# A change to a kernel

A Trainium2 kernel in Tile. Each change is traced through the code before it is run; then its result is given, and at the end why.

## The inputs

From the reference program:

~~~python
D_MODEL = 1024
BATCH = 1
SEQ = 512
DEPTH = 2
HEAD_DIM = 64
DIFF_HEADS = 4
DIFF_VDIM = 2 * HEAD_DIM
SB_HEADS = 8
DIFF_WIDTH = DIFF_HEADS * DIFF_VDIM
SB_WIDTH = SB_HEADS * HEAD_DIM
MIX_WIDTH = DIFF_WIDTH + SB_WIDTH
DIFF_QK = DIFF_HEADS * 2 * HEAD_DIM
SB_QK = SB_HEADS * HEAD_DIM
IN_WIDTH = 2 * DIFF_QK + DIFF_WIDTH + 2 * SB_QK + SB_WIDTH
Q_BLOCK = 128
PEER_HEADS = 8
N_KEYS = 128
N_EXPERTS = N_KEYS * N_KEYS
PEER_TOPK = 16
HALF_Q = 128
QUERY_DIM = 2 * HALF_Q
TOKEN_CHUNK = 128
DEEPNORM_ALPHA = (2.0 * DEPTH) ** 0.25
DEEPNORM_BETA = (8.0 * DEPTH) ** -0.25
LN_EPS = 1e-5
RMS_EPS = 1e-5
kernel_name = "hymba_diff_stickbreak_peer_deepnorm"
_drawn_inputs = setup_inputs
def setup_inputs(seed: int = 0) -> dict:
    key = jax.random.key(seed)
    ks = jax.random.split(key, 16)
    f32 = jnp.float32
    beta = DEEPNORM_BETA
    col_scale = np.concatenate([np.ones(2 * DIFF_QK), np.full(DIFF_WIDTH, beta),
                                np.ones(2 * SB_QK), np.full(SB_WIDTH, beta)]).astype(np.float32)
    x = jax.random.normal(ks[0], (BATCH, SEQ, D_MODEL), f32)
    w_in = jax.random.normal(ks[1], (DEPTH, D_MODEL, IN_WIDTH), f32) * (D_MODEL ** -0.5) * jnp.asarray(col_scale)
    lam_q1 = 0.1 * jax.random.normal(ks[2], (DEPTH, HEAD_DIM), f32)
    lam_k1 = 0.1 * jax.random.normal(ks[3], (DEPTH, HEAD_DIM), f32)
    lam_q2 = 0.1 * jax.random.normal(ks[4], (DEPTH, HEAD_DIM), f32)
    lam_k2 = 0.1 * jax.random.normal(ks[5], (DEPTH, HEAD_DIM), f32)
    subln_g = 1.0 + 0.02 * jax.random.normal(ks[6], (DEPTH, DIFF_VDIM), f32)
    w_o = jax.random.normal(ks[7], (DEPTH, MIX_WIDTH, D_MODEL), f32) * (MIX_WIDTH ** -0.5) * beta
    ln1_g = 1.0 + 0.02 * jax.random.normal(ks[8], (DEPTH, D_MODEL), f32)
    ln1_b = 0.02 * jax.random.normal(ks[9], (DEPTH, D_MODEL), f32)
    w_query = jax.random.normal(ks[10], (DEPTH, D_MODEL, PEER_HEADS * QUERY_DIM), f32) * (D_MODEL ** -0.5)
    sub_keys = jax.random.normal(ks[11], (DEPTH, PEER_HEADS, 2, N_KEYS, HALF_Q), f32) * (HALF_Q ** -0.5)
    expert_u = jax.random.normal(ks[12], (DEPTH, N_EXPERTS, D_MODEL), f32) * (D_MODEL ** -0.5) * beta
    expert_v = jax.random.normal(ks[13], (DEPTH, N_EXPERTS, D_MODEL), f32) * beta
    ln2_g = 1.0 + 0.02 * jax.random.normal(ks[14], (DEPTH, D_MODEL), f32)
    ln2_b = 0.02 * jax.random.normal(ks[15], (DEPTH, D_MODEL), f32)
    return {"x": x, "w_in": w_in, "lam_q1": lam_q1, "lam_k1": lam_k1, "lam_q2": lam_q2,
            "lam_k2": lam_k2, "subln_g": subln_g, "w_o": w_o, "ln1_g": ln1_g, "ln1_b": ln1_b,
            "w_query": w_query, "sub_keys": sub_keys, "expert_u": expert_u, "expert_v": expert_v,
            "ln2_g": ln2_g, "ln2_b": ln2_b}
def setup_inputs(seed=0):
    import zlib
    import numpy as np
    out = dict(_drawn_inputs(seed))
    spreads = {}
    factors = {'lam_q2': 3.183, 'subln_g': 5.009}
    for name, (base, spread) in spreads.items():
        noise = np.random.default_rng([zlib.crc32(name.encode()), seed]).standard_normal(out[name].shape)
        drawn = base * np.exp(spread * noise) if base else spread * noise
        out[name] = __import__('jax').numpy.asarray(drawn.astype(out[name].dtype))
    for name, factor in factors.items():
        out[name] = (out[name] * factor).astype(out[name].dtype)
    return out
~~~

## The kernel

This version passes the check below.

~~~python
import math
from contextlib import ExitStack
import concourse.bass as bass
import concourse.tile as tile
from concourse import mybir
from concourse._compat import with_exitstack
from concourse.masks import make_identity
F32 = mybir.dt.float32
F32R = mybir.dt.float32r
BF16 = mybir.dt.bfloat16
I32 = mybir.dt.int32
U32 = mybir.dt.uint32
AF = mybir.ActivationFunctionType
ALU = mybir.AluOpType
AX = mybir.AxisListType
P = 128
D = 1024
S = 512
DC = D // P
DEPTH = 2
HD = 64
DH = 4
VD = 128
SH = 8
PH = 8
TOPK = 16
NSEL = PH * TOPK
ALPHA = (2.0 * DEPTH) ** 0.25
EPS = 1e-5
NEG = -1.0e30
SCALE = HD ** -0.5
SLOPES = [2.0 ** (-8.0 * (i + 1) / DH) for i in range(DH)]
ROWS = [(0, 1, 16), (1, 1, 8), (2, 1, 5), (3, 1, 4), (4, 1, 3), (5, 3, 2), (8, 8, 1)]
NCAND = sum(n * m for _, n, m in ROWS)
BLK_A = [0, 1]
BLK_B = [2, 3]
EC = 512
NEC = P * P // EC
GT = 32
HH = PH // 2
AHEAD = 7
TOK = [0, 1]
REACH = 8
AWAY = 6
NT = 4
NTG = len(BLK_B) * P // GT
class Traced:
    def __init__(self, eng, log):
        self.eng, self.log = eng, log
    def __getattr__(self, name):
        f = getattr(self.eng, name)
        if not callable(f):
            return f
        def call(*args, **kwargs):
            r = f(*args, **kwargs)
            ins = getattr(r, "ins", None)
            if ins is not None:
                self.log.append(ins)
            return r
        return call
class TracedCore:
    def __init__(self, nc):
        self.log = {}
        for n in ("tensor", "vector", "scalar", "gpsimd"):
            self.log[n] = []
            setattr(self, n, Traced(getattr(nc, n), self.log[n]))
        self.sync = nc.sync
@with_exitstack
def trunk(ctx: ExitStack, tc: tile.TileContext, x, w_in, lam, subln_g, w_o, ln1, ln2,
          w_query, keysT, u0, u1, v0, v1, ut, vd, out):
    core = tc.nc
    nc = TracedCore(core)
    ur, vr = [u0, u1], [v0, v1]
    const = ctx.enter_context(tc.tile_pool(name="const", bufs=1))
    prm = ctx.enter_context(tc.tile_pool(name="prm", bufs=2))
    stp = ctx.enter_context(tc.tile_pool(name="stp", bufs=4))
    t4p = ctx.enter_context(tc.tile_pool(name="t4p", bufs=18))
    hap = ctx.enter_context(tc.tile_pool(name="hap", bufs=3))
    lnp = ctx.enter_context(tc.tile_pool(name="lnp", bufs=2))
    gat = ctx.enter_context(tc.tile_pool(name="gat", bufs=6))
    d2p = ctx.enter_context(tc.tile_pool(name="d2p", bufs=17))
    sel = ctx.enter_context(tc.tile_pool(name="sel", bufs=2))
    sml = ctx.enter_context(tc.tile_pool(name="sml", bufs=6))
    psp = ctx.enter_context(tc.tile_pool(name="psp", bufs=8, space=bass.MemoryType.PSUM))
    drm = ctx.enter_context(tc.tile_pool(name="drm", bufs=1, space=bass.MemoryType.DRAM))
    def rows(ap, n):
        return bass.AP(tensor=ap.tensor, offset=ap.offset, ap=[[0, P], [1, n]])
    def psum():
        return psp.tile([P, 512], F32, name="ps")
    def st_tile(dt=F32):
        return stp.tile([P, 4, 512], dt, name="st")
    def t4(dt=F32):
        return t4p.tile([P, D], dt, name="t4")
    def a2(dt=F32):
        return d2p.tile([P, 512], dt, name="d2")
    def a2h():
        return d2p.tile([P, 1024], BF16, name="d2")
    def fold(t, k):
        return t.rearrange("p (a b) -> p a b", a=k)
    free = {"PE": 0.0, "DVE": 0.0, "ACT": 0.0, "POOL": 0.0, "DMA": 0.0}
    slack = {"PE": 0.0, "DVE": 0.0, "ACT": 0.0, "POOL": 2.0, "DMA": 10.0}
    done, clock, threads = {}, [0.0], []
    def cost(lat=0.0, soft="", **engines):
        return lat, engines, soft
    def pick(**engines):
        eng = min(engines, key=lambda e: free[e] + engines[e])
        free[eng] += engines[eng]
        return eng
    def spawn(gen, lead):
        threads.append({"gen": gen, "lead": lead, "ready": clock[0], "at": clock[0], "next": None})
    marks = {n: [] for n in nc.log}
    nosync = mybir.DependencyInfo(mybir.DependencyClass.NoSync, mybir.DependencyReason.DATA)
    def bound(start):
        for n, log in nc.log.items():
            m = marks[n]
            while len(m) > 1 and m[1][0] <= start - REACH:
                m.pop(0)
            if log and m and m[0][0] <= start - REACH:
                for ins in log:
                    tc.add_manual_dep(ins, m[0][1], nosync, reason="plan")
            if log:
                m.append((start, log[-1].name))
                log.clear()
    def run_threads():
        def advance(th):
            th["next"] = next(th["gen"], StopIteration)
            bound(th["at"])
            if th["next"] is StopIteration:
                threads.remove(th)
        while threads:
            ready = []
            for th in list(threads):
                if th["next"] is None:
                    clock[0] = th["ready"]
                    advance(th)
                while isinstance(th["next"], str) and th["next"] in done:
                    th["ready"] = clock[0] = max(th["ready"], done[th["next"]])
                    advance(th)
                if th["next"] is StopIteration or isinstance(th["next"], str):
                    continue
                lat, engines, soft = th["next"]
                start = max([th["ready"]] + [free[e] - slack[e] for e in engines if e != soft])
                ready.append((start, th))
            first = min(t for t, _ in ready) + 5
            start, th = min((x for x in ready if x[0] <= first), key=lambda x: x[1]["ready"] - x[1]["lead"])
            lat, engines, soft = th["next"]
            th["at"] = start
            for e, c in engines.items():
                free[e] = max(free[e], start) + c
            tc.cur_priority = 100000 + int(10 * start)
            th["ready"] = start + (lat or max([c for e, c in engines.items() if e != "DMA"]))
            clock[0] = max([th["ready"]] + [free[e] for e in engines if e != "DMA"])
            advance(th)
    ident = const.tile([P, P], F32, name="ident")
    make_identity(core, ident)
    ndist = const.tile([P, S], F32, name="ndist")
    nc.gpsimd.iota(ndist, pattern=[[1, S]], base=P - S, channel_multiplier=-1,
                   allow_small_or_imprecise_dtypes=True)
    nc.gpsimd.affine_select(out=ndist, in_=ndist, pattern=[[-1, S]],
                            compare_op=ALU.is_ge, fill=NEG, base=S - P, channel_multiplier=1)
    mask_s = const.tile([P, P], F32, name="mask_s")
    nc.vector.memset(mask_s, 1.0)
    nc.gpsimd.affine_select(out=mask_s, in_=mask_s, pattern=[[-1, P]],
                            compare_op=ALU.is_gt, fill=0.0, base=0, channel_multiplier=1)
    neg_s = const.tile([P, P], F32, name="neg_s")
    nc.vector.memset(neg_s, 0.0)
    nc.gpsimd.affine_select(out=neg_s, in_=neg_s, pattern=[[-1, P]],
                            compare_op=ALU.is_gt, fill=NEG, base=0, channel_multiplier=1)
    one = const.tile([P, 1], F32, name="one")
    nc.vector.memset(one, 1.0)
    iota_c = const.tile([P, NCAND, TOPK], BF16, name="iota_c")
    nc.gpsimd.iota(iota_c, pattern=[[1, NCAND], [0, TOPK]], base=0, channel_multiplier=0,
                   allow_small_or_imprecise_dtypes=True)
    iota_b = const.tile([P, P], F32, name="iota_b")
    nc.gpsimd.iota(iota_b, pattern=[[1, P]], base=0, channel_multiplier=0,
                   allow_small_or_imprecise_dtypes=True)
    wins = [const.tile([P, 32 * 32], F32, name=f"win{n}") for n in range(2)] if TOK else []
    for w in wins:
        nc.vector.memset(w, 0.0)
    mhalf = const.tile([P, DH], F32, name="mhalf")
    nc.vector.memset(mhalf, -0.5)
    hs = {}
    on_chip = set()
    for b in range(S // P):
        hs[b] = x[b * P:(b + 1) * P, :]
    hdram = {(l, k, b): drm.tile([P, D], F32, name=f"hd{l}{k}{b}")
             for l in range(DEPTH) for k in range(2) for b in BLK_B}
    gdram = [drm.tile([P, NTG, P, GT], F32, name=f"gd{l}") for l in range(DEPTH)]
    def load_h(b):
        if b in on_chip:
            return hs[b]
        t = hap.tile([P, D], F32, name="ha") if b in BLK_A else t4()
        nc.sync.dma_start(t, hs[b])
        if b in BLK_A:
            hs[b] = t
            on_chip.add(b)
        return t
    def transpose8(dst, src):
        for a in range(2):
            pt = psum()
            for c in range(4):
                nc.tensor.transpose(pt[:, c * P:(c + 1) * P], src[:, (4 * a + c) * P:(4 * a + c + 1) * P], ident)
            nc.scalar.copy(dst[:, 4 * a:4 * a + 4, :].rearrange("p c t -> p (c t)"), pt)
    def layer_norm(r, gb, a=""):
        yield cost(lat=3.0, DVE=1.4)
        st = sml.tile([P, 2, 6], F32, name=a + "ln_st", bufs=2)
        for i in range(2):
            nc.vector.bn_stats(out=st[:, i, :], in_=r[:, i * 512:(i + 1) * 512])
        mv = sml.tile([P, 2], F32, name=a + "ln_mv", bufs=2)
        nc.vector.bn_aggr(out=mv, in_=st)
        ve = sml.tile([P, 1], F32, name=a + "ln_ve", bufs=2)
        nc.vector.tensor_scalar_add(ve, mv[:, 1:2], EPS)
        rs = sml.tile([P, 1], F32, name=a + "ln_rs", bufs=2)
        nc.gpsimd.tensor_tensor(rs, ve, mhalf[:, 0:1], op=ALU.pow)
        yield cost(lat=3.2, DVE=2.9)
        nc.vector.tensor_scalar(r, r, mv[:, 0:1], rs, op0=ALU.subtract, op1=ALU.mult)
        nc.vector.tensor_mul(r, r, gb[0])
        nc.vector.tensor_add(r, r, gb[1])
    def ln_params(src, l, pool=None):
        gb = [(pool or lnp).tile([P, D], F32, name="row" if pool else "ln") for _ in range(2)]
        for n in range(2):
            nc.sync.dma_start(gb[n], rows(src[l, n], D))
        return gb
    LP = {}
    def layer_params(l):
        p = {}
        lamt = a2()[:, :4 * HD].rearrange("p (a b) -> p a b", a=4)
        nc.sync.dma_start(lamt.rearrange("p a b -> p (a b)"), rows(lam[l], 4 * HD))
        tmp = a2()
        s2 = sml.tile([P, 2], F32, name="lam_s")
        for i in range(2):
            nc.vector.scalar_tensor_tensor(tmp[:, :HD], lamt[:, 2 * i, :], 1.0, lamt[:, 2 * i + 1, :],
                                           op0=ALU.mult, op1=ALU.mult, accum_out=s2[:, i:i + 1])
        e2 = sml.tile([P, 2], F32, name="lam_e")
        nc.scalar.activation(e2, s2, AF.Exp)
        li = 0.8 - 0.6 * math.exp(-0.3 * l)
        p["nlam"] = prm.tile([P, 1], F32, name="nlam")
        nc.vector.scalar_tensor_tensor(p["nlam"], e2[:, 1:2], -li, e2[:, 0:1],
                                       op0=ALU.add, op1=ALU.subtract)
        p["sub_g"] = prm.tile([P, VD], F32, name="sub_g")
        nc.sync.dma_start(p["sub_g"], rows(subln_g[l], VD))
        nc.vector.tensor_scalar_mul(p["sub_g"], p["sub_g"], 1.0 - li)
        LP[l] = p
    def w_chunk(src, n):
        ts = []
        for a in range(2):
            t = st_tile()
            nc.sync.dma_start(t.rearrange("p c f -> p (c f)"), src[n, a])
            ts.append(t)
        return lambda c, s: ts[c // 4][:, c % 4, s]
    ALL = slice(0, 512)
    KV, SC, HT, HQ = {}, {}, {}, {}
    def pipeline(items, stages, skew, c):
        n = len(items)
        state = [None] * n
        for i in range(n + skew[-1]):
            yield c
            for k, stage in sorted(zip(skew, stages), key=lambda x: -x[0]):
                if 0 <= i - k < n:
                    state[i - k] = stage(items[i - k], state[i - k])
    def attention(l, b, q, mixT):
        kv = (b + 1) * P
        pr = LP[l]
        o_sb = fold(t4()[:, :512], DH)
        def scores(h, _):
            mx = sml.tile([P, 2], F32, name="mx")
            sm = sml.tile([P, 2], F32, name="smx")
            nmx = sml.tile([P, 2], F32, name="nmx")
            if 2 * kv <= 512:
                t = a2()
                t0 = [t[:, :kv], t[:, kv:2 * kv]]
            else:
                t0 = [a2()[:, :kv] for _ in range(2)]
            for m in range(2):
                sc = psum()
                r = slice(m * HD, (m + 1) * HD)
                for sb in range(b + 1):
                    nc.tensor.matmul(sc[:, sb * P:(sb + 1) * P], lhsT=q[r, h, :],
                                     rhs=KV[l, sb][0][r, h, :], start=True, stop=True)
                nc.vector.tensor_tensor_reduce(out=t0[m], in0=sc[:, :kv],
                                               in1=ndist[:, S - kv:], op0=ALU.add, op1=ALU.max,
                                               scale=1.0, scalar=-3.0e38, accum_out=mx[:, m:m + 1])
            nc.vector.tensor_scalar_mul(nmx, mx, -SLOPES[h])
            for m in range(2):
                nc.scalar.activation(t0[m], t0[m], AF.Exp, scale=SLOPES[h], bias=nmx[:, m:m + 1],
                                     accum_out=sm[:, m:m + 1])
            return t0, sm
        def weights(h, st):
            t0, sm = st
            rc = sml.tile([P, 2], F32, name="rc")
            nc.vector.reciprocal(rc, sm)
            nc.vector.tensor_mul(rc[:, 1:2], rc[:, 1:2], pr["nlam"])
            dg = sml.tile([P, 2, P], F32, name="dg", bufs=3)
            for m in range(2):
                nc.vector.tensor_scalar_mul(dg[:, m, :], ident, rc[:, m:m + 1])
            return t0, dg
        def combine(h, st):
            t0, dg = st
            aT = psum()
            for sb in range(b + 1):
                for m in range(2):
                    nc.tensor.matmul(aT[:, sb * P:(sb + 1) * P], lhsT=t0[m][:, sb * P:(sb + 1) * P],
                                     rhs=dg[:, m, :], start=(m == 0), stop=(m == 1))
            nc.scalar.copy(t0[0], aT[:, :kv])
            return t0[0]
        def values(h, aT):
            o_ps = psum()
            for sb in range(b + 1):
                nc.tensor.matmul(o_ps[:, :VD], lhsT=aT[:, sb * P:(sb + 1) * P],
                                 rhs=KV[l, sb][1][:, 0, h * VD:(h + 1) * VD],
                                 start=(sb == 0), stop=(sb == b))
            nc.scalar.copy(o_sb[:, h, :], o_ps[:, :VD])
        per = max(1, 512 // kv)
        def sb_scores(pair, _):
            res = []
            for heads in pair:
                z, e = psum(), a2()
                w = kv * len(heads)
                for i, hd in enumerate(heads):
                    g, j = divmod(hd, 2)
                    r = slice(j * HD, (j + 1) * HD)
                    for sb in range(b + 1):
                        nc.tensor.matmul(z[:, i * kv + sb * P:i * kv + (sb + 1) * P], lhsT=q[r, 4 + g, :],
                                         rhs=KV[l, sb][0][r, 4 + g, :], start=True, stop=True)
                nc.scalar.activation(e[:, :w], z[:, :w], AF.Abs)
                nc.scalar.activation(e[:, :w], e[:, :w], AF.Exp, scale=-1.0)
                res.append((heads, z, e, w))
            return res
        def sb_logs(pair, st):
            for heads, z, e, w in st:
                nc.scalar.activation(e[:, :w], e[:, :w], AF.Ln, bias=1.0)
            return st
        def sb_sums(pair, st):
            for heads, z, e, w in st:
                n = len(heads)
                diag = e[:, :w].rearrange("p (n k) -> p n k", n=n)[:, :, kv - P:]
                nc.vector.scalar_tensor_tensor(e[:, :w], z[:, :w], 0.0, e[:, :w], op0=ALU.max, op1=ALU.add)
                nc.vector.tensor_tensor(diag, diag, mask_s.unsqueeze(1).to_broadcast([P, n, P]), op=ALU.mult)
                for i in range(n):
                    er = e[:, i * kv:(i + 1) * kv][:, ::-1]
                    nc.vector.tensor_tensor_scan(out=er, data0=one.to_broadcast([P, kv]), data1=er,
                                                 initial=0.0, op0=ALU.mult, op1=ALU.add)
                nc.vector.tensor_sub(e[:, :w], z[:, :w], e[:, :w])
                nc.vector.tensor_tensor(diag, diag, neg_s.unsqueeze(1).to_broadcast([P, n, P]), op=ALU.add)
            return st
        def sb_weights(pair, st):
            for heads, z, e, w in st:
                nc.scalar.activation(e[:, :w], e[:, :w], AF.Exp)
            return st
        def sb_turn(pair, st):
            for heads, z, e, w in st:
                wT = psum()
                for c in range(0, w, P):
                    nc.tensor.transpose(wT[:, c:c + P], e[:, c:c + P], ident)
                nc.scalar.copy(e[:, :w], wT[:, :w])
            return st
        def sb_values(pair, st):
            for heads, z, e, w in st:
                oT = psum()
                for i, hd in enumerate(heads):
                    g, j = divmod(hd, 2)
                    for sb in range(b + 1):
                        nc.tensor.matmul(oT[j * HD:(j + 1) * HD, i * P:(i + 1) * P],
                                         lhsT=KV[l, sb][1][:, 1, hd * HD:(hd + 1) * HD],
                                         rhs=e[:, i * kv + sb * P:i * kv + (sb + 1) * P],
                                         start=(sb == 0), stop=(sb == b))
                g, j = divmod(heads[0], 2)
                r = slice(j * HD, (j + 1) * HD)
                nc.scalar.copy(mixT[r, DH + g:DH + g + len(heads), :],
                               oT[r, :len(heads) * P].rearrange("p (n t) -> p n t", t=P))
        f = kv / 512
        for_diff = cost(lat=3.0, PE=(b + 1) * 0.86, DVE=1.2 * f + 0.7, ACT=1.6 * f + 0.6)
        yield from pipeline(list(range(DH)), (scores, weights, combine, values), (0, 1, 2, 3), for_diff)
        done[f"diff {l} {b}"] = clock[0]
        yield f"sb {l} {b}"
        yield cost(lat=4.0, DVE=1.8)
        ss = sml.tile([P, DH], F32, name="ss")
        junk = a2()
        for h in range(DH):
            nc.vector.scalar_tensor_tensor(junk[:, :VD], o_sb[:, h, :], 1.0, o_sb[:, h, :], op0=ALU.mult,
                                           op1=ALU.mult, accum_out=ss[:, h:h + 1])
        nc.vector.tensor_scalar(ss, ss, 1.0 / VD, EPS, op0=ALU.mult, op1=ALU.add)
        rms = sml.tile([P, DH], F32, name="rms")
        nc.gpsimd.tensor_tensor(rms, ss, mhalf, op=ALU.pow)
        units = [list(range(i + j, i + j + 2 * per, 2)) for i in range(0, SH, 2 * per) for j in range(2)]
        g = kv * per / 512
        pairs = [units[i:i + 2] for i in range(0, len(units), 2)]
        n = len(pairs)
        for_sb = cost(lat=4.0, PE=(b + 1) * per * 1.2 * n / (n + 3), DVE=(3.8 * g + per) * n / (n + 3),
                      ACT=(5 * g + 0.6 + 2.6) * n / (n + 3))
        yield from pipeline(pairs, (sb_scores, sb_logs, sb_sums, sb_weights, sb_turn, sb_values),
                            (0, 0, 0, 1, 2, 3) if b == 0 else (0, 0, 1, 2, 2, 3), for_sb)
        yield cost(lat=2.0, DVE=0.8, PE=0.9, ACT=0.5)
        for h in range(DH):
            nc.vector.scalar_tensor_tensor(o_sb[:, h, :], o_sb[:, h, :], rms[:, h:h + 1], pr["sub_g"],
                                           op0=ALU.mult, op1=ALU.mult)
        dT = psum()
        for h in range(DH):
            nc.tensor.transpose(dT[:, h * P:(h + 1) * P], o_sb[:, h, :], ident)
        nc.scalar.copy(mixT[:, 0:DH, :].rearrange("p c t -> p (c t)"), dT)
    def mixer(l, blks, order, tails):
        hq = {}
        for b in blks:
            if l > 0:
                yield f"h {l} {b}"
            yield cost(lat=1.0, PE=1.8, ACT=1.0)
            h = load_h(b)
            hq[b] = [fold(t4(), DC)]
            transpose8(hq[b][0], h)
            KV[l, b] = (fold(t4(), 2 * DH), fold(t4(), 2))
        for n, key in ((1, "dk"), (2, "dv"), (0, "dq"), (4, "sk"), (5, "sv"), (3, "sq")):
            o = int(key[0] == "s")
            for b in blks:
                yield cost(PE=6.9, ACT=0.5, **({"DMA": 5.8} if b == blks[0] else {}))
                if b == blks[0]:
                    w = w_chunk(w_in[l], n)
                hT = hq[b][0]
                if key == "dq":
                    hq[b].append(fold(t4(), DC))
                ps = psum()
                if key[1] == "v":
                    for c in range(DC):
                        nc.tensor.matmul(ps, lhsT=hT[:, c, :], rhs=w(c, ALL),
                                         start=(c == 0), stop=(c == DC - 1))
                    nc.scalar.copy(KV[l, b][1][:, o, :], ps)
                else:
                    for f in range(4):
                        for c in range(DC):
                            nc.tensor.matmul(ps[:, f * P:(f + 1) * P], lhsT=w(c, slice(f * P, (f + 1) * P)),
                                             rhs=hT[:, c, :], start=(c == 0), stop=(c == DC - 1))
                    if key[1] == "k":
                        nc.scalar.copy(KV[l, b][0][:, 4 * o:4 * o + 4, :].rearrange("p a b -> p (a b)"), ps)
                    else:
                        for f in range(4):
                            nc.scalar.activation(hq[b][1][:, 4 * o + f, :], ps[:, f * P:(f + 1) * P], AF.Copy,
                                                 scale=SCALE if o else SCALE / SLOPES[f])
            if key in ("dq", "sq"):
                for b in blks:
                    done[("d %d %d" if o == 0 else "sb %d %d") % (l, b)] = clock[0]
            if key == "dq":
                for b, after in order:
                    spawn(heads(l, b, after, hq[b]), 50.0 if (l, b) == (0, 0) else 4.0)
                for tail in tails:
                    spawn(mixer_out(l, tail, hq), 50.0 if (l, tail[0]) == (0, 0) else 4.0)
    def heads(l, b, after, hq):
        if after:
            yield after
        yield from attention(l, b, hq[1], hq[0])
        done[f"mixed {l} {b}"] = clock[0]
    def mixer_out(l, tail, hq):
        r = {}
        for b in tail:
            yield f"mixed {l} {b}"
        for n in range(2):
            for b in tail:
                yield cost(PE=6.9, DVE=0.6, **({"DMA": 5.8} if b == tail[0] else {}))
                if b == tail[0]:
                    w = w_chunk(w_o[l], n)
                if n == 0:
                    r[b] = load_h(b)
                mo = psum()
                for c in range(DC):
                    nc.tensor.matmul(mo, lhsT=hq[b][0][:, c, :], rhs=w(c, ALL),
                                     start=(c == 0), stop=(c == DC - 1))
                rn = r[b][:, n * 512:(n + 1) * 512]
                nc.vector.scalar_tensor_tensor(rn, rn, ALPHA, mo, op0=ALU.mult, op1=ALU.add)
        gb = ln_params(ln1, l)
        for b in tail:
            yield from layer_norm(r[b], gb)
            yield cost(lat=2.0, PE=1.8, ACT=1.0)
            transpose8(hq[b][0], r[b])
            if b in BLK_B:
                hs[b] = hdram[l, 0, b]
                nc.sync.dma_start(hs[b], r[b])
        for n in range(4):
            for b in tail:
                yield cost(PE=7.8, ACT=1.0, **({"DMA": 6.1} if b == tail[0] else {}))
                if b == tail[0]:
                    w = w_chunk(w_query[l], n)
                    keys = fold(a2(), 4)
                    nc.sync.dma_start(keys, keysT[l, :, 4 * n:4 * n + 4, :])
                if n % 2 == 0:
                    SC.setdefault((l, b), []).append(fold(t4(), 8))
                    if n == 0 and b in BLK_B:
                        spawn(gates(l, b), 40.0)
                ps = psum()
                for f in range(4):
                    for c in range(DC):
                        nc.tensor.matmul(ps[:, f * P:(f + 1) * P], lhsT=w(c, slice(f * P, (f + 1) * P)),
                                         rhs=hq[b][0][:, c, :], start=(c == 0), stop=(c == DC - 1))
                qT = a2()
                nc.scalar.copy(qT, ps)
                sp = psum()
                for f in range(4):
                    nc.tensor.matmul(sp[:, f * P:(f + 1) * P], lhsT=qT[:, f * P:(f + 1) * P], rhs=keys[:, f, :],
                                     start=True, stop=True)
                nc.scalar.copy(SC[l, b][n // 2][:, 4 * (n % 2):4 * (n % 2) + 4, :].rearrange("p a b -> p (a b)"), sp)
                if n % 2:
                    done[f"scores {l} {b} {n // 2}"] = clock[0]
        for b in tail:
            if b in BLK_B:
                HT[b] = hq[b][0]
                xlo, xhi = HQ[b] = [fold(t4(F32R), DC) for _ in range(2)]
                nc.scalar.activation(xhi, hq[b][0], AF.Copy)
                nc.vector.tensor_tensor(xlo, hq[b][0], xhi.bitcast(F32), op=ALU.subtract)
            done[f"scores {l} {b}"] = clock[0]
    def best16(rows, val, pos):
        lo, hi = slice(0, 8), slice(8, 16)
        for s, h, p in rows:
            nc.vector.max(out=val(h, p, lo), in_=s)
        for s, h, p in rows:
            nc.vector.max_index(out=pos(h, p, lo), in_max=val(h, p, lo), in_values=s)
        for s, h, p in rows:
            nc.vector.match_replace(out=s, in_to_replace=val(h, p, lo), in_values=s, imm_value=NEG)
        for s, h, p in rows:
            nc.vector.max(out=val(h, p, hi), in_=s)
        for s, h, p in rows:
            nc.vector.max_index(out=pos(h, p, hi), in_max=val(h, p, hi), in_values=s)
    def select(l, b, half, idf, gate):
        yield f"scores {l} {b} {half}"
        yield "select"
        del done["select"]
        sc = SC[l, b][half]
        tmp = a2()
        tv = tmp[:, 0:128].rearrange("p (h a k) -> p h a k", h=HH, a=2)
        ti = tmp[:, 128:256].rearrange("p (h a k) -> p h a k", h=HH, a=2).bitcast(U32)
        tf = tmp[:, 256:384].rearrange("p (h a k) -> p h a k", h=HH, a=2)
        bv = fold(tmp[:, 384:448], HH)
        bp = fold(tmp[:, 448:512], HH).bitcast(U32)
        yield cost(DVE=0.9 * 2 * HH)
        best16([(sc[:, n, :], n // 2, n % 2) for n in range(2 * HH)],
               lambda h, p, k: tv[:, h, p, k], lambda h, p, k: ti[:, h, p, k])
        yield cost(DVE=2.0)
        nc.vector.tensor_copy(tf, ti)
        nc.vector.tensor_scalar_mul(tf[:, :, 0, :], tf[:, :, 0, :], 128.0)
        cand = a2()
        cs, ci = (fold(cand[:, n * 256:n * 256 + HH * NCAND], HH) for n in range(2))
        for t, o in ((tv, cs), (tf, ci)):
            at = 0
            for a, n, m in ROWS:
                nc.vector.tensor_tensor(
                    o[:, :, at:at + n * m].rearrange("p h (n m) -> p h n m", m=m),
                    t[:, :, 0, a:a + n].unsqueeze(3).to_broadcast([P, HH, n, m]),
                    t[:, :, 1, 0:m].unsqueeze(2).to_broadcast([P, HH, n, m]), op=ALU.add)
                at += n * m
        yield cost(DVE=0.6 * HH)
        pf = sel.tile([P, HH, TOPK], BF16, name="pf")
        best16([(cs[:, h, :], h, 0) for h in range(HH)], lambda h, p, k: bv[:, h, k], lambda h, p, k: bp[:, h, k])
        nc.vector.tensor_copy(pf, bp)
        prod = []
        for h in range(HH + 1):
            yield cost(DVE=1.35, POOL=1.9)
            if h < HH:
                eq = a2h()[:, :NCAND * TOPK].rearrange("p (n k) -> p n k", k=TOPK)
                nc.vector.tensor_tensor(eq, iota_c, pf[:, h, :].unsqueeze(1).to_broadcast([P, NCAND, TOPK]),
                                        op=ALU.is_equal)
                pr = t4()[:, :NCAND * TOPK].rearrange("p (n k) -> p n k", k=TOPK)
                nc.gpsimd.tensor_tensor(pr, eq, ci[:, h, :].unsqueeze(2).to_broadcast([P, NCAND, TOPK]),
                                        op=ALU.mult)
                prod.append(pr)
            if h > 0:
                nc.vector.tensor_reduce(out=idf[:, half * HH + h - 1, :], in_=prod[h - 1].rearrange("p n k -> p k n"),
                                        axis=AX.X, op=ALU.add)
        yield cost(DVE=0.6, ACT=0.2)
        gt = gate[:, half * HH:(half + 1) * HH, :]
        nc.vector.tensor_tensor(gt, bv, bv[:, :, 0:1].to_broadcast([P, HH, TOPK]), op=ALU.subtract)
        nc.scalar.activation(gt, gt, AF.Exp)
        gs = sel.tile([P, HH], F32, name="gs")
        nc.vector.tensor_reduce(out=gs, in_=gt, axis=AX.X, op=ALU.add)
        nc.vector.reciprocal(gs, gs)
        nc.vector.tensor_tensor(gt, gt, gs.unsqueeze(2).to_broadcast([P, HH, TOPK]), op=ALU.mult)
        done["select"] = clock[0]
    def selected():
        return (sel.tile([P, PH, TOPK], F32, name="idf"), sel.tile([P, PH, TOPK], F32, name="gate"))
    def indices(l, b):
        yield f"scores {l} {b} 0"
        idf, gate = selected()
        idx = [sel.tile([P, NSEL // 2], I32, name=f"idx{n}") for n in range(2)]
        picks[l, b] = (idx, gate)
        for half in range(2):
            yield from select(l, b, half, idf, gate)
            nc.vector.tensor_copy(idx[half], idf[:, half * HH:(half + 1) * HH, :].rearrange("p h k -> p (h k)"))
            done[f"idx {l} {b} {half}"] = clock[0]
        if b in TOK:
            yield cost(lat=1.5, PE=0.2, DVE=0.4)
            pt = psum()
            nc.tensor.transpose(pt[:, :P], idf.rearrange("p h k -> p (h k)"), ident)
            idxT = sel.tile([P, P], I32, name="idxT")
            nc.vector.tensor_copy(idxT, pt[:, :P])
            picks[l, b] = (idx, gate, idxT)
    def token_products(src, idxT, c, y):
        yield cost(lat=2.0, PE=0.3, ACT=0.4)
        ct = psum()
        nc.tensor.transpose(ct[:, :P], c, ident)
        cT = a2()[:, :P]
        nc.scalar.copy(cT, ct[:, :P])
        H = 32
        for s in range(2):
            for q in range(2):
                nc.scalar.copy(wins[q].rearrange("p (i z) -> p i z", z=H)[:, :, H - 1],
                               cT[:, (2 * s + q) * H:(2 * s + q + 1) * H])
            ps = psum()
            todo = []
            def products(i, rows):
                at = (H - 1) * i + H - 1
                def quarter(q, a):
                    o = H * (2 * a + q)
                    return nc.tensor.matmul(ps[o:o + H, :], lhsT=wins[q][:, at:at + H],
                                            rhs=rows[q][:, a * 512:(a + 1) * 512],
                                            start=(i == 0), stop=(i == H - 1))
                first = quarter(1, 0)
                with tc.high_priority(offset=90000), tc.issue_after(first.ins):
                    for q, a in ((1, 1), (0, 0), (0, 1)):
                        quarter(q, a)
            for i in range(H):
                yield cost(lat=2.1, soft="PE", PE=0.95, POOL=2.08, DMA=3.2)
                if len(todo) == AWAY // 2:
                    products(*todo.pop(0))
                rows = []
                for q in range(2):
                    g = gat.tile([P, D], F32, name="row")
                    t = (2 * s + q) * H + i
                    nc.gpsimd.indirect_dma_start(out=g, out_offset=None, in_=src,
                                                 in_offset=bass.IndirectOffsetOnAxis(ap=idxT[:, t:t + 1], axis=0))
                    rows.append(g)
                todo.append((i, rows))
            for x in todo:
                yield cost(lat=3.0, PE=0.95)
                products(*x)
            yield cost(lat=3.0, ACT=0.6)
            o = a2()
            nc.scalar.copy(o, ps)
            for a in range(2):
                nc.sync.dma_start(y[64 * s:64 * s + 64, a * 512:(a + 1) * 512], o[64 * a:64 * a + 64, :])
    def gathers(l, b):
        yield f"turn {l} {b}"
        yield f"idx {l} {b} 0"
        idx, gate = picks[l, b][:2]
        h1 = hs[b]
        c = sel.tile([P, NSEL], F32, name="c")
        def pace(dve):
            return cost(lat=1.2, soft="DVE" if b == BLK_A[0] else "", DVE=dve, POOL=1.04, DMA=1.6)
        def row(src, s):
            g = gat.tile([P, D], F32, name="row")
            nc.gpsimd.indirect_dma_start(out=g, out_offset=None, in_=src,
                                         in_offset=bass.IndirectOffsetOnAxis(
                                             ap=idx[s // (NSEL // 2)][:, s % (NSEL // 2):s % (NSEL // 2) + 1], axis=0))
            return g
        def dot(s, g):
            nc.vector.scalar_tensor_tensor(g, g, 1.0, h1, op0=ALU.mult, op1=ALU.mult, accum_out=c[:, s:s + 1])
        todo = []
        for s in range(NSEL):
            if s == NSEL // 2:
                yield f"idx {l} {b} 1"
            yield pace(1.3)
            if len(todo) == AWAY:
                dot(*todo.pop(0))
            todo.append((s, row(ur[l], s)))
        for x in todo:
            yield cost(lat=1.8, DVE=1.3)
            dot(*x)
        yield cost(lat=2.0, DVE=0.2, ACT=1.6)
        nc.scalar.activation(c, c, AF.Gelu)
        nc.vector.tensor_mul(c, c, gate.rearrange("p h k -> p (h k)"))
        y = hap.tile([P, D], F32, name="ha")
        if b in TOK:
            yield from token_products(vr[l], picks[l, b][2], c, y)
        else:
            def add(s, g):
                if s == 0:
                    nc.vector.tensor_scalar_mul(y, g, c[:, s:s + 1])
                else:
                    nc.vector.scalar_tensor_tensor(y, g, c[:, s:s + 1], y, op0=ALU.mult, op1=ALU.add)
            todo = []
            for s in range(NSEL):
                yield pace(1.35)
                if len(todo) == AWAY:
                    add(*todo.pop(0))
                todo.append((s, row(vr[l], s)))
            for x in todo:
                yield cost(lat=1.8, DVE=1.35)
                add(*x)
        b2 = (l, b + 1) if b + 1 in BLK_A else (l + 1, BLK_A[0])
        done["turn %d %d" % b2] = clock[0]
        gb = ln_params(ln2, l, gat)
        yield cost(lat=1.5, DVE=1.2)
        nc.vector.scalar_tensor_tensor(y, h1, ALPHA, y, op0=ALU.mult, op1=ALU.add)
        yield from layer_norm(y, gb, "a")
        hs[b] = y
        done[f"h {l + 1} {b}"] = clock[0]
        if l == DEPTH - 1:
            nc.sync.dma_start(out[b * P:(b + 1) * P, :], y)
    def gates(l, b):
        yield f"scores {l} {b} 0"
        yield "gates"
        del done["gates"]
        idf, gate = selected()
        for half in range(2):
            yield from select(l, b, half, idf, gate)
        idf, gate = (t.rearrange("p h k -> p (h k)") for t in (idf, gate))
        yield cost(lat=3.0, DVE=1.2, PE=0.7, ACT=0.4)
        ii = a2(I32)[:, :2 * NSEL].rearrange("p (a k) -> p a k", a=2)
        nc.vector.tensor_copy(ii[:, 1, :], idf)
        nc.vector.tensor_single_scalar(ii[:, 0, :], ii[:, 1, :], 7, op=ALU.arith_shift_right)
        nc.vector.tensor_single_scalar(ii[:, 1, :], ii[:, 1, :], 127, op=ALU.bitwise_and)
        fi = a2()[:, :2 * NSEL].rearrange("p (a k) -> p a k", a=2)
        nc.vector.tensor_copy(fi, ii)
        pt = psum()
        for n, src in enumerate((fi[:, 0, :], fi[:, 1, :], gate)):
            nc.tensor.transpose(pt[:, n * P:(n + 1) * P], src, ident)
        ijg = fold(a2()[:, :3 * P], 3)
        nc.scalar.copy(ijg.rearrange("p a t -> p (a t)"), pt[:, :3 * P])
        def hots(t):
            hot, w = (fold(a2(), NT) for _ in range(2))
            for k in range(NT):
                nc.vector.tensor_scalar(hot[:, k, :], iota_b, ijg[:, 1, t + k:t + k + 1], None, op0=ALU.is_equal)
                nc.vector.tensor_scalar(w[:, k, :], iota_b, ijg[:, 0, t + k:t + k + 1],
                                        ijg[:, 2, t + k:t + k + 1], op0=ALU.is_equal, op1=ALU.mult)
            return hot, w
        stg = {}
        def products(tg, t0, hot, w):
            if t0 == 0:
                stg[tg] = [fold(st_tile().rearrange("p c f -> p (c f)"), 64) for _ in range(2)]
            ps = psum()
            for n in range(NT):
                nc.tensor.matmul(ps[:, n * P:(n + 1) * P], lhsT=hot[:, n, :], rhs=w[:, n, :],
                                 start=True, stop=True)
            ps = fold(ps, NT)
            for a in range(2):
                nc.scalar.copy(stg[tg][a][:, :, t0:t0 + NT].rearrange("p i t -> p t i"),
                               ps[:, :, a * 64:(a + 1) * 64])
            if t0 + NT == GT:
                for a in range(2):
                    nc.sync.dma_start(gdram[l][:, BLK_B.index(b) * (P // GT) + tg, a * 64:(a + 1) * 64, :],
                                      stg[tg][a])
        todo = []
        for t in range(0, P, NT):
            yield cost(lat=1.6, DVE=1.6, ACT=0.9, PE=1.0)
            todo.append((t // GT, t % GT, *hots(t)))
            if len(todo) > 1:
                products(*todo.pop(0))
        products(*todo.pop(0))
        done[f"gates {l} {b}"] = done["gates"] = clock[0]
    def split(raw):
        for q in range(2):
            part = raw[:, 2 * q:2 * q + 2, :]
            hi, lo = (fold(t4(F32R), 2) for _ in range(2))
            nc.scalar.activation(hi, part, AF.Copy)
            eng = pick(POOL=2.8, DVE=1.2)
            (nc.gpsimd if eng == "POOL" else nc.vector).tensor_tensor(
                lo, part, hi.bitcast(F32), op=ALU.subtract)
            yield q, hi, lo
    def dense(l):
        for b in BLK_B:
            yield f"scores {l} {b}"
        ag, Sp = {}, {}
        def first(ec):
            native = ec < AHEAD
            for a in range(2):
                if native:
                    yield cost(PE=6.9, DMA=2.92)
                else:
                    yield cost(PE=5.25, ACT=1.9, DMA=2.92)
                if a == 0:
                    ap = {b: psum() for b in BLK_B}
                raw = st_tile()
                nc.sync.dma_start(raw.rearrange("p c f -> p (c f)"), ut[l, ec, a])
                if native:
                    for b in BLK_B:
                        for c in range(4):
                            d = a * 4 + c
                            nc.tensor.matmul(ap[b], lhsT=HT[b][:, d, :], rhs=raw[:, c, :],
                                             start=(d == 0), stop=(d == DC - 1))
                    continue
                for q, hi, lo in split(raw):
                    for b in BLK_B:
                        for c in range(2):
                            d = a * 4 + q * 2 + c
                            xlo, xhi = (t[:, d, :] for t in HQ[b])
                            nc.tensor.matmul(ap[b], lhsT=xhi, rhs=hi[:, c, :], start=(d == 0), stop=False)
                            nc.tensor.matmul(ap[b], lhsT=xhi, rhs=lo[:, c, :], start=False, stop=False)
                            nc.tensor.matmul(ap[b], lhsT=xlo, rhs=hi[:, c, :], start=False, stop=(d == DC - 1))
            ag[ec] = fold(t4(), 2)
            for n, b in enumerate(BLK_B):
                nc.scalar.activation(ag[ec][:, n, :], ap[b], AF.Gelu)
        def weigh(ec):
            yield cost(PE=1.8, DVE=2.4, ACT=2.0, DMA=1.5)
            g = t4().rearrange("p (g i t) -> p g i t", g=NTG, t=GT)
            nc.sync.dma_start(g, gdram[l][:, :, ec * (EC // P):(ec + 1) * (EC // P), :])
            for n, b in enumerate(BLK_B):
                s = ag[ec][:, n, :]
                tp = psum()
                for i in range(EC // P):
                    nc.tensor.transpose(tp[:, i * P:(i + 1) * P], s[:, i * P:(i + 1) * P], ident)
                k = P // GT
                v4 = lambda t: t.rearrange("p (i g t) -> p i g t", i=EC // P, g=k)
                nc.vector.tensor_tensor(v4(s), v4(tp), g[:, n * k:(n + 1) * k].rearrange("p g i t -> p i g t"),
                                        op=ALU.mult)
                shi, slo = a2(F32R), a2(F32R)
                nc.scalar.activation(shi, s, AF.Copy)
                nc.vector.tensor_tensor(slo, s, shi.bitcast(F32), op=ALU.subtract)
                Sp[ec, b] = (shi, slo)
        def second(ec):
            for a in range(2):
                yield cost(PE=5.25, ACT=1.9, DMA=2.92)
                raw = st_tile()
                nc.sync.dma_start(raw.rearrange("p c f -> p (c f)"), vd[l, ec * 2 + a])
                for q, hi, lo in split(raw):
                    i = a * 2 + q
                    start, stop = ec == 0 and i == 0, ec == NEC - 1 and i == 3
                    for b in BLK_B:
                        shi, slo = (t[:, i * P:(i + 1) * P] for t in Sp[ec, b])
                        for n in range(2):
                            nc.tensor.matmul(y[b][n], lhsT=shi, rhs=hi[:, n, :], start=start, stop=False)
                            nc.tensor.matmul(y[b][n], lhsT=shi, rhs=lo[:, n, :], start=False, stop=False)
                        for n in range(2):
                            nc.tensor.matmul(y[b][n], lhsT=slo, rhs=hi[:, n, :], start=False, stop=stop)
        ahead = max(AHEAD, 1)
        for ec in range(ahead):
            yield from first(ec)
        for b in BLK_B:
            yield f"gates {l} {b}"
        y = {b: [psum() for _ in range(2)] for b in BLK_B}
        yield from weigh(0)
        for ec in range(NEC):
            if ahead < NEC and ahead < ec + 3:
                yield from first(ahead)
                ahead += 1
            if ec + 1 < NEC:
                yield from weigh(ec + 1)
            yield from second(ec)
        gb = ln_params(ln2, l)
        rs = {}
        for b in BLK_B:
            yield cost(lat=1.5, DVE=1.2)
            r = rs[b] = load_h(b)
            for n in range(2):
                rn = r[:, n * 512:(n + 1) * 512]
                nc.vector.scalar_tensor_tensor(rn, rn, ALPHA, y[b][n], op0=ALU.mult, op1=ALU.add)
        for b in BLK_B:
            yield from layer_norm(rs[b], gb)
            hs[b] = hdram[l, 1, b] if l < DEPTH - 1 else out[b * P:(b + 1) * P, :]
            nc.sync.dma_start(hs[b], rs[b])
            done[f"h {l + 1} {b}"] = clock[0]
    def rest():
        for l in range(DEPTH):
            yield f"sb {l} 0"
            yield from mixer(l, [1, 2, 3], [(2, None), (3, f"diff {l} 2"), (1, f"diff {l} 3")], [[2], [3, 1]])
            yield from dense(l)
    def early(l, b):
        if l > 0:
            yield f"gates {l - 1} {BLK_B[-1]}"
        yield from mixer(l, [b], [(b, None)], [[b]])
    for l in range(DEPTH):
        layer_params(l)
    done["turn 0 0"] = done["select"] = done["gates"] = 0.0
    picks = {}
    for l in range(DEPTH):
        spawn(early(l, 0), 50.0 if l == 0 else 20.0)
        for b in BLK_A:
            spawn(indices(l, b), 0.0)
            spawn(gathers(l, b), 0.0)
    spawn(rest(), 3.0)
    run_threads()
def kernel(**inputs):
    import numpy as np
    import concourse.bacc as bacc
    from concourse.bass_utils import run_bass_kernel_spmd as run
    i = {k: np.asarray(v) for k, v in inputs.items()}
    L = DEPTH
    def chunks(w):
        n = w.shape[-1] // 512
        w = w.reshape(L, 2, 4, P, n, 512).transpose(0, 4, 1, 3, 2, 5)
        return np.ascontiguousarray(w).reshape(L, n, 2, P, 2048)
    ut = i["expert_u"].reshape(L, NEC, EC, 2, 4, P).transpose(0, 1, 3, 5, 4, 2)
    vd = i["expert_v"].reshape(L, P // 2, 2, P, D).transpose(0, 1, 3, 2, 4)
    arrays = {
        "x": np.ascontiguousarray(i["x"].reshape(S, D)),
        "w_in": chunks(i["w_in"]),
        "lam": np.stack([i["lam_q1"], i["lam_k1"], i["lam_q2"], i["lam_k2"]], axis=1),
        "subln_g": np.ascontiguousarray(i["subln_g"]),
        "w_o": chunks(i["w_o"]),
        "ln1": np.stack([i["ln1_g"], i["ln1_b"]], axis=1),
        "ln2": np.stack([i["ln2_g"], i["ln2_b"]], axis=1),
        "w_query": chunks(i["w_query"]),
        "keysT": np.ascontiguousarray(i["sub_keys"].reshape(L, 2 * PH, P, P).transpose(0, 3, 1, 2)),
        "u0": np.ascontiguousarray(i["expert_u"][0]),
        "u1": np.ascontiguousarray(i["expert_u"][1]),
        "v0": np.ascontiguousarray(i["expert_v"][0]),
        "v1": np.ascontiguousarray(i["expert_v"][1]),
        "ut": np.ascontiguousarray(ut).reshape(L, NEC, 2, P, 2048),
        "vd": np.ascontiguousarray(vd).reshape(L, P // 2, P, 2048),
    }
    nc = bacc.Bacc("TRN2", target_bir_lowering=False, num_devices=1)
    args = [nc.dram_tensor(n, a.shape, mybir.dt.from_np(a.dtype), kind="ExternalInput").ap()
            for n, a in arrays.items()]
    args.append(nc.dram_tensor("out", (S, D), F32, kind="ExternalOutput").ap())
    with tile.TileContext(nc, schedule_with_timeline_sim=True) as tc:
        trunk(tc, *args)
    r = run(nc, [arrays], core_ids=[0])
    return r.results[0]["out"].reshape(1, S, D)
~~~

## The check

Each version is built for the chip and then run in the instruction-level simulator with its race detector on. The run must end, and the outputs must be finite and agree with the reference within bounds. A version can fail by a data race, a semaphore race, a deadlock, NaN or inf, wrong values, a read of memory that it has not written, or a refusal by the build. The simulator fills memory that was never written with NaN and refuses most reads of bytes that still belong to an earlier tile. Tile gives a tile its slot at its first write; tiles of one tag take their slots in the order in which the code first writes them, while other ready work may be reordered; a deadlock over slots is found when the kernel is built. The race detector takes semaphore waits and drains, with what follows from them, as order. Queue order serves between TensorE's matmuls and transposes, except in the row-tile case below; on another engine it does not order a compute instruction's write after an earlier compute instruction's read, whatever the distance. It also counts as data races, when nothing orders them, two engines on one PSUM bank and 32-partition quadrant, reads included; two matmuls from different row tiles of one tiling mode into one bank and quadrant; and two Pool instructions in which different Q7 cores both read or both write the same 16 partitions, the cores being counted from each operand's start partition. A wait on an engine's compute instruction covers its earlier compute instructions. Most reads of SBUF or PSUM bytes last written under another tensor's name are refused, padding included.

## Change 1, to the kernel above

~~~diff
--- before.py
+++ after.py
@@ -77,8 +77,8 @@
     t4p = ctx.enter_context(tc.tile_pool(name="t4p", bufs=18))
     hap = ctx.enter_context(tc.tile_pool(name="hap", bufs=3))
     lnp = ctx.enter_context(tc.tile_pool(name="lnp", bufs=2))
-    gat = ctx.enter_context(tc.tile_pool(name="gat", bufs=6))
-    d2p = ctx.enter_context(tc.tile_pool(name="d2p", bufs=17))
+    gat = ctx.enter_context(tc.tile_pool(name="gat", bufs=9))
+    d2p = ctx.enter_context(tc.tile_pool(name="d2p", bufs=11))
     sel = ctx.enter_context(tc.tile_pool(name="sel", bufs=2))
     sml = ctx.enter_context(tc.tile_pool(name="sml", bufs=6))
     psp = ctx.enter_context(tc.tile_pool(name="psp", bufs=8, space=bass.MemoryType.PSUM))
~~~

### Trace

1. The diff has one hunk. Pool `gat` goes from 6 to 9 slots (tag "row", 4096 B each). Pool `d2p` goes from 17 to 11 slots (tag "d2", 2048 B each). No shape, index, PSUM bank, semaphore or instruction is edited.

2. Space. `gat` adds 3 × 4096 = 12288 B and `d2p` gives back 6 × 2048 = 12288 B.
   - const: 512+2048+512+512+32+1600+512+8192+32 = 13952.
   - prm 1088, stp 32768, t4p 73728, hap 12288, lnp 8192, gat 36864, d2p 22528.
   - sel: 2 × 2720 = 5440. sml: 1536+3072+640 = 5248.
   - The total is 212096 B against about 208 KiB, the same as before, so no refusal for space.

3. Do nine "row" slots disturb the gathers? `if len(todo) == AWAY` keeps at most 6 rows before the next `row(...)`. `token_products` keeps three pairs, popped before the next pair is gathered. `ln_params(ln2, l, gat)` takes two more after the rows are consumed. More slots only remove waits here, and new writes still follow the releases that Tile tracks.

4. Can 11 "d2" slots give wrong data? Tile allots a slot only after all accessors of its previous owner, so a shortage appears as waiting. The question is whether some wait closes a cycle.

5. Attention, block 3 differential part: kv = 512, so `t0 = [a2()[:, :kv] for _ in range(2)]` takes two tiles per head. A middle trip runs values(i-3), combine(i-2), weights(i-1), scores(i), leaving 1+2+2 = 5 live. Stick-breaking for blocks 2 and 3 has per = 1, two units per pair and skew (0,0,1,2,2,3), leaving three pairs, or 6 tiles. Block 1 has two pairs, or 4 tiles.

6. The three attention threads are all released by `done["sb ..."]` together. Blocks 2 and 3 alone can hold 12 tiles in program order, and 16 with block 1. Is 12 against 11 already a cycle? The blocked write is the `AF.Abs` into `e`. The other thread's `sb_values` comes later, needs only a PSUM slot and existing `e` tiles, and frees two slots. Other ready work may pass the blocked one, so a small excess can drain here. The `plan` edges, REACH = 8, limit how far that goes. This place is tight, not proven.

7. Dense phase. `weigh(ec + 1)` precedes `second(ec)`. Each weigh makes `shi, slo = a2(F32R), a2(F32R)` for two blocks, or 4 tiles. From that weigh until the end of `second(ec)` 8 tiles are live: first trip ec 0 and 1, middle 15 and 16, and only 4 on the last trip. This window is roughly 12 of about 28 units of PE cost per trip.

8. What runs beside it? `early(1, 0)` waits for `gates 0 3` and `h 1 0`, so it and `indices(1, 0)` fall beside `dense(0)`, which has 32 trips. `gathers(0, 1)` also runs there. Its 128 dots last at least 166 units, then `token_products` holds `cT` through two sets of 32 trips. The early layer-1 mixer needs about 90 PE units, shared with dense, so its select can plausibly meet that `cT`.

9. A select holds `tmp` for its whole length, `cand` from the sums to the last product, and one `eq` per head trip. The count is 8 + `cT` + `tmp` + `cand` = 11, and `eq` is the twelfth. With 17 slots it fits.

10. Follow the blocked `eq`. `cand` is still read through `ci` by the product of this head, and `tmp` holds `bv` until the gate is formed, so both wait on `eq`. The Sp tiles wait on the matmuls of `second(ec)`, whose `hi, lo` come from `t4`. The select's `pr = t4()` is first written from `eq`, and the later `hi, lo` must be first written after it. So `eq` waits for Sp, Sp for `hi`, `hi` for `pr`, and `pr` for `eq`. `cT` ends only after many later gathers, whose plan edges also reach back. Unlike step 6, this is a closed ring.

11. Is the coincidence certain? Two halves give eight `eq` tiles, spread over tens of units, against a window covering about 40% of each dense trip. Attention of block 0 (3 tiles) or `keys` plus `qT` (2) beside the 8 and `cT` gives 11 or 12 as well. The exact interleaving comes from `run_threads`, whose full timeline is not worked out here, so this is likely rather than proven.

12. Weighing: space is unchanged, the gather side gains slack, and no ordering for data is lost. The fault met first would be slot starvation of "d2", found while the kernel is built, with the ring of step 10 as the clearest form and step 6 adding pressure earlier. The forecast is a deadlock, with doubt left by the interleaving.

Verdict before the run: it deadlocks (chance of passing: 32 in 100).

### Result

The version deadlocked.

~~~text
DeadlockException: Deadlock detected!
Tile ln_15849 (needed by I-15851, InstDMACopy from kernel.py::222) is waiting for a slot of tag 'ln' (without tag= or offset=, a tile's tag is its name) of pool 'lnp' (bufs=2); all of that tag's slots are held by ln_13693, ln_13694.
Tile d2_8062 (needed by I-8063, InstTensorCopy from kernel.py::55) is waiting for a slot of tag 'd2' (without tag= or offset=, a tile's tag is its name) of pool 'd2p' (bufs=11); all of that tag's slots are held by d2_7669, d2_7670, d2_7679, d2_7680, d2_7841, d2_7992, d2_7993, d2_8002, d2_8003, d2_8008, d2_8027.
Tile st_8352 (needed by I-8353, InstDMACopy from kernel.py::807) is waiting for a slot of tag 'st' (without tag= or offset=, a tile's tag is its name) of pool 'stp' (bufs=4); all of that tag's slots are held by st_8145, st_8191, st_8235, st_8310.
Tile row_8387 (needed by I-8390, InstDMACopy from kernel.py::55) is waiting for a slot of tag 'row' (without tag= or offset=, a tile's tag is its name) of pool 'gat' (bufs=9); all of that tag's slots are held by row_7887, row_7980, row_8071, row_8132, row_8141, row_8185, row_8231, row_8278, row_8306.
If the tiles on a line above must be live at the same time, raise bufs= for their tag or give some of them another tag.
  line 898, in kernel: with tile.TileContext(nc, schedule_with_timeline_sim=True) as tc:
~~~

## Why change 1 failed

Another version passed the same check. Against the failing version:

~~~diff
--- before.py
+++ after.py
@@ -74,11 +74,11 @@
     const = ctx.enter_context(tc.tile_pool(name="const", bufs=1))
     prm = ctx.enter_context(tc.tile_pool(name="prm", bufs=2))
     stp = ctx.enter_context(tc.tile_pool(name="stp", bufs=4))
-    t4p = ctx.enter_context(tc.tile_pool(name="t4p", bufs=18))
+    t4p = ctx.enter_context(tc.tile_pool(name="t4p", bufs=17))
     hap = ctx.enter_context(tc.tile_pool(name="hap", bufs=3))
     lnp = ctx.enter_context(tc.tile_pool(name="lnp", bufs=2))
     gat = ctx.enter_context(tc.tile_pool(name="gat", bufs=9))
-    d2p = ctx.enter_context(tc.tile_pool(name="d2p", bufs=11))
+    d2p = ctx.enter_context(tc.tile_pool(name="d2p", bufs=12))
     sel = ctx.enter_context(tc.tile_pool(name="sel", bufs=2))
     sml = ctx.enter_context(tc.tile_pool(name="sml", bufs=6))
     psp = ctx.enter_context(tc.tile_pool(name="psp", bufs=8, space=bass.MemoryType.PSUM))
~~~

The message reports starvation of tag "d2". Lowering `d2p` to `bufs=11` causes it. `weigh(ec + 1)` runs before `second(ec)`, and each `weigh` makes `shi, slo = a2(F32R), a2(F32R)` for two blocks, so 2 × 4 = 8 tiles live. The held names fit: d2_7669, 7670, 7679, 7680 and d2_7992, 7993, 8002, 8003. Another three, d2_7841, 8008 and 8027, come from other threads, so 11 are held and d2_8062, first written by an InstTensorCopy, is the twelfth.

The message does not name the ring, and the source line that it gives for d2_8062, line 55, is only `r = f(*args, **kwargs)` in the `Traced` wrapper. Likely the write is one of the `nc.scalar.copy` calls into a fresh `a2()` (`cT`, `o` or `qT`), and the `tc.add_manual_dep(ins, m[0][1], nosync, reason="plan")` edges keep later ScalarE work, such as the `hi` copies of `split`, behind it. Then the matmuls of `second(ec)` never free the Sp tiles. The waits on "st", "row" and "ln" likely follow.

The repair's `bufs=12` removes the shortage in the order as generated. It cures this ring, with no proven margin beyond it. The `t4p` cut to 17 pays for it: 212096 + 2048 − 4096 = 210048 B. The passing kernel was protected by `bufs=17`.

The rule, that a tile waits at its first write for a free slot of its tag, comes from the statement of the check and the message.

On a chip. The build stops while the instructions are being ordered, so no program exists and nothing reaches a chip.

The trace in hindsight. The right outcome was reached by a partly wrong ring. Steps 7 to 9 decided it: 8 Sp tiles plus three others fill 11 slots, as the message lists.

Step 9, "`eq` is the twelfth", is false: `eq` is first written by `nc.vector.tensor_tensor`, while d2_8062 is needed by an InstTensorCopy.

Step 10, "`hi` for `pr`", stays open: no "t4" tile waits in the message, but the message does not name the ring.

Step 7's "about 28 units" is false: `first` costs 2 × 5.25 from `AHEAD` on, `weigh` 1.8 and `second` 2 × 5.25, so a full trip costs 22.8 and the window of 12.3 is about 54% of it, not the 40% of step 11. The trips for ec 0 to 4 run no `first` at all.

Step 8's claim that `cT` is held through two sets of 32 trips is also false: its last read is the copy into `wins` at the start of the second set, so it spans only the first set.

Step 8's overlap of threads was a guess, as step 11 admits; which tiles are d2_7841, 8008 and 8027 stays open. The attention pressure of step 6 is not reported as the stop, and the passing version keeps that code with 12 slots. Step 2's 212096 B recounts correctly.

To carry over. When a change lowers the `bufs` of a tag shared by several interleaved threads, add up the tiles that the longest-held producer keeps live (here 8 between `weigh(ec + 1)` and the end of `second(ec)`) and those of every thread beside it. Then check whether scheduling edges stop the work that would free them.
